# Gate-table one-hot construction: first-key rows factored into high and low digits and shared between the vector and GpSimd engines

A Trainium2 kernel in raw Bass, reviewed for correctness before it was run.

## The reference

~~~python
import math
import jax, jax.numpy as jnp
from jax import lax
import numpy as np
D_MODEL = 1024
BATCH = 1
SEQ = 1024
DEPTH = 1
CHUNK = 64
POOL_WIDTH = 512
POOL_WINDOWS = (2, 4, 8, 16)
POOL_GROUPS = len(POOL_WINDOWS)
POOL_GROUP_DIM = POOL_WIDTH // POOL_GROUPS
HEAD_DIM = 64
N_Q_HEADS = 8
N_KV_HEADS = 2
GQA_GROUP = N_Q_HEADS // N_KV_HEADS
WINDOW = 128
WINDOW_CHUNKS = WINDOW // CHUNK
ROPE_THETA = 500000.0
ROT_DIM = HEAD_DIM // 4
Q_WIDTH = N_Q_HEADS * HEAD_DIM
KV_WIDTH = N_KV_HEADS * HEAD_DIM
IN_WIDTH = POOL_WIDTH + Q_WIDTH + 2 * KV_WIDTH + 2 * D_MODEL
SPLITS = (POOL_WIDTH,
          POOL_WIDTH + Q_WIDTH,
          POOL_WIDTH + Q_WIDTH + KV_WIDTH,
          POOL_WIDTH + Q_WIDTH + 2 * KV_WIDTH,
          POOL_WIDTH + Q_WIDTH + 2 * KV_WIDTH + D_MODEL)
PEER_HEADS = 8
PEER_QDIM = 256
PEER_HALF = PEER_QDIM // 2
N_KEYS = 128
N_EXPERTS = N_KEYS * N_KEYS
PEER_TOPK = 16
PEER_BLOCK = 128
EPS = 1e-6
kernel_name = "chunk_causal_pool_swa_peer_hybrid"
def rms_norm(x, g):
    xf = x.astype(jnp.float32)
    r = lax.rsqrt(jnp.mean(xf * xf, axis=-1, keepdims=True) + EPS)
    return (xf * r * g.astype(jnp.float32)).astype(x.dtype)
def rope_tables(seq):
    pos = jnp.arange(seq, dtype=jnp.float32)
    inv = ROPE_THETA ** (-jnp.arange(0, ROT_DIM, 2, dtype=jnp.float32) / ROT_DIM)
    ang = pos[:, None] * inv[None, :]
    return jnp.cos(ang)[:, None, :], jnp.sin(ang)[:, None, :]
def apply_partial_rope(t, cos, sin):
    tf = t.astype(jnp.float32)
    half = ROT_DIM // 2
    r1, r2, rest = tf[..., :half], tf[..., half:ROT_DIM], tf[..., ROT_DIM:]
    out = jnp.concatenate([r1 * cos - r2 * sin, r2 * cos + r1 * sin, rest], axis=-1)
    return out.astype(t.dtype)
def pool_mixer(p, w_grp, scale):
    B, S, _ = p.shape
    pf = p.astype(jnp.float32)
    cs = jnp.concatenate([jnp.zeros((B, 1, POOL_WIDTH), jnp.float32),
                          jnp.cumsum(pf, axis=1)], axis=1)
    t = jnp.arange(S)
    outs = []
    for g, w in enumerate(POOL_WINDOWS):
        sl = slice(g * POOL_GROUP_DIM, (g + 1) * POOL_GROUP_DIM)
        c = cs[..., sl]
        lo = jnp.maximum(t + 1 - w, 0)
        cnt = (t + 1 - lo).astype(jnp.float32)[None, :, None]
        mean = (c[:, t + 1] - c[:, lo]) / cnt
        pooled = (mean - pf[..., sl]).astype(p.dtype)
        outs.append(jnp.einsum('bsc,cd->bsd', pooled, w_grp[g]))
    return jnp.concatenate(outs, axis=-1) * scale
def window_attention(q, k, v, sinks):
    B, S = q.shape[:2]
    n_c = S // CHUNK
    qc = q.reshape(B, n_c, CHUNK, N_KV_HEADS, GQA_GROUP, HEAD_DIM)
    kc = k.reshape(B, n_c, CHUNK, N_KV_HEADS, HEAD_DIM)
    vc = v.reshape(B, n_c, CHUNK, N_KV_HEADS, HEAD_DIM)
    pad = ((0, 0), (1, 0), (0, 0), (0, 0), (0, 0))
    kb = jnp.concatenate([jnp.pad(kc[:, :-1], pad), kc], axis=2)
    vb = jnp.concatenate([jnp.pad(vc[:, :-1], pad), vc], axis=2)
    scores = jnp.einsum('bcqhgd,bckhd->bchgqk', qc, kb).astype(jnp.float32)
    scores = scores * (1.0 / math.sqrt(HEAD_DIM))
    key_slot = jnp.arange(WINDOW_CHUNKS * CHUNK)
    valid = (key_slot[None, :] >= CHUNK) | (jnp.arange(n_c)[:, None] > 0)
    scores = jnp.where(valid[None, :, None, None, None, :], scores, -1e30)
    sink = sinks.astype(jnp.float32).reshape(N_KV_HEADS, GQA_GROUP)
    sink = jnp.broadcast_to(sink[None, None, :, :, None, None], scores.shape[:-1] + (1,))
    probs = jax.nn.softmax(jnp.concatenate([scores, sink], axis=-1), axis=-1)[..., :-1]
    out = jnp.einsum('bchgqk,bckhd->bcqhgd', probs.astype(v.dtype), vb)
    return out.reshape(B, S, Q_WIDTH)
def peer_layer(h, w_q, keys_1, keys_2, expert_down, expert_up):
    B, S, D = h.shape
    T = B * S
    ht = h.reshape(T, D)
    q = (ht @ w_q).reshape(T, PEER_HEADS, PEER_QDIM)
    s1 = jnp.einsum('thd,kd->thk', q[..., :PEER_HALF], keys_1).astype(jnp.float32)
    s2 = jnp.einsum('thd,kd->thk', q[..., PEER_HALF:], keys_2).astype(jnp.float32)
    v1, i1 = lax.top_k(s1, PEER_TOPK)
    v2, i2 = lax.top_k(s2, PEER_TOPK)
    cand = (v1[..., :, None] + v2[..., None, :]).reshape(T, PEER_HEADS, PEER_TOPK * PEER_TOPK)
    vals, ci = lax.top_k(cand, PEER_TOPK)
    e_idx = (jnp.take_along_axis(i1, ci // PEER_TOPK, axis=-1) * N_KEYS
             + jnp.take_along_axis(i2, ci % PEER_TOPK, axis=-1))
    gates = jax.nn.softmax(vals, axis=-1)
    n_blk = T // PEER_BLOCK
    def block(args):
        hb, eb, gb = args
        u = jnp.take(expert_down, eb, axis=0)
        act = jax.nn.gelu(jnp.einsum('td,thkd->thk', hb, u).astype(jnp.float32))
        wv = (gb * act).astype(expert_up.dtype)
        vv = jnp.take(expert_up, eb, axis=0)
        return jnp.einsum('thk,thkd->td', wv, vv)
    y = lax.map(block, (ht.reshape(n_blk, PEER_BLOCK, D),
                        e_idx.reshape(n_blk, PEER_BLOCK, PEER_HEADS, PEER_TOPK),
                        gates.reshape(n_blk, PEER_BLOCK, PEER_HEADS, PEER_TOPK)))
    return y.reshape(B, S, D).astype(h.dtype)
def setup_inputs(seed: int = 0) -> dict:
    key = jax.random.key(seed)
    ks = jax.random.split(key, 17)
    f32 = jnp.float32
    n = lambda k, shape: jax.random.normal(k, shape, f32)
    return {
        "x": n(ks[0], (BATCH, SEQ, D_MODEL)),
        "g_mix": 1.0 + 0.02 * n(ks[1], (DEPTH, D_MODEL)),
        "w_in": n(ks[2], (DEPTH, D_MODEL, IN_WIDTH)) * D_MODEL ** -0.5,
        "w_pool_grp": n(ks[3], (DEPTH, POOL_GROUPS, POOL_GROUP_DIM, POOL_GROUP_DIM)) * POOL_GROUP_DIM ** -0.5,
        "pool_scale": 1.0 + 0.02 * n(ks[4], (DEPTH, POOL_WIDTH)),
        "attn_sinks": 0.5 * n(ks[5], (DEPTH, N_Q_HEADS)),
        "w_branch_pool": n(ks[6], (DEPTH, POOL_WIDTH, D_MODEL)) * POOL_WIDTH ** -0.5,
        "w_branch_attn": n(ks[7], (DEPTH, Q_WIDTH, D_MODEL)) * Q_WIDTH ** -0.5,
        "w_out": n(ks[8], (DEPTH, D_MODEL, D_MODEL)) * D_MODEL ** -0.5,
        "g_ffn": 1.0 + 0.02 * n(ks[9], (DEPTH, D_MODEL)),
        "w_peer_q": n(ks[10], (DEPTH, D_MODEL, PEER_HEADS * PEER_QDIM)) * D_MODEL ** -0.5,
        "peer_keys_1": n(ks[11], (DEPTH, N_KEYS, PEER_HALF)) * PEER_HALF ** -0.5,
        "peer_keys_2": n(ks[12], (DEPTH, N_KEYS, PEER_HALF)) * PEER_HALF ** -0.5,
        "expert_down": n(ks[13], (DEPTH, N_EXPERTS, D_MODEL)) * D_MODEL ** -0.5,
        "expert_up": n(ks[14], (DEPTH, N_EXPERTS, D_MODEL)) * PEER_HEADS ** -0.5,
        "g_final": 1.0 + 0.02 * n(ks[15], (D_MODEL,)),
    }
def reference(x, g_mix, w_in, w_pool_grp, pool_scale, attn_sinks, w_branch_pool,
              w_branch_attn, w_out, g_ffn, w_peer_q, peer_keys_1, peer_keys_2,
              expert_down, expert_up, g_final):
    B, S, _ = x.shape
    cos, sin = rope_tables(S)
    for l in range(DEPTH):
        h = rms_norm(x, g_mix[l])
        z = h @ w_in[l]
        p, q, k, v, gate_pool, gate_attn = jnp.split(z, SPLITS, axis=-1)
        q = apply_partial_rope(q.reshape(B, S, N_Q_HEADS, HEAD_DIM), cos, sin)
        k = apply_partial_rope(k.reshape(B, S, N_KV_HEADS, HEAD_DIM), cos, sin)
        v = v.reshape(B, S, N_KV_HEADS, HEAD_DIM)
        y_pool = pool_mixer(p, w_pool_grp[l], pool_scale[l]) @ w_branch_pool[l]
        y_attn = window_attention(q, k, v, attn_sinks[l]) @ w_branch_attn[l]
        merged = jax.nn.sigmoid(gate_pool) * y_pool + jax.nn.sigmoid(gate_attn) * y_attn
        x = x + merged @ w_out[l]
        x = x + peer_layer(rms_norm(x, g_ffn[l]), w_peer_q[l], peer_keys_1[l],
                           peer_keys_2[l], expert_down[l], expert_up[l])
    return rms_norm(x, g_final)
_drawn_inputs = setup_inputs
def setup_inputs(seed=0):
    import zlib
    import numpy as np
    out = dict(_drawn_inputs(seed))
    spreads = {}
    factors = {'g_mix': 2.83, 'pool_scale': 9.47, 'attn_sinks': 64.0, 'g_final': 23.536, 'g_ffn': 22.391}
    for name, (base, spread) in spreads.items():
        noise = np.random.default_rng([zlib.crc32(name.encode()), seed]).standard_normal(out[name].shape)
        drawn = base * np.exp(spread * noise) if base else spread * noise
        out[name] = __import__('jax').numpy.asarray(drawn.astype(out[name].dtype))
    for name, factor in factors.items():
        out[name] = (out[name] * factor).astype(out[name].dtype)
    return out
~~~

## The kernel before

This version passed the check below.

Parts that the change does not touch are left out, as marked.

~~~python
from contextlib import ExitStack
import concourse.bass as bass
from concourse import mybir
import numpy as np
P = 128
D = 1024
KD = D // P
T = 1024
TG = 512
NG = T // TG
TT = TG // P
NBLK = T // P
POOL_W = 512
NPOOL = 4
PAD = 16
NH = 8
HD = 64
CH = 64
PH = 8
NK = 128
NPAIR = NK // 2
TOPK = 16
NSEL = PH * TOPK
EPS = 1e-6
DB = 3
ND = NBLK - DB
DT = ND * P
LEAD = (TT - DB) * P
DENSE = [*range(TT, NBLK), *range(DB, TT)]
SPLIT = ((0, 2), (2, ND))
HALF_ROW = TOPK // 2
NCAND = TOPK + (HALF_ROW - 1) * HALF_ROW + HALF_ROW
NEG_BIG = -3.4028234e38
NBANK = 8
RING = 3
# ... lines 36 to 39 left out
ALU = mybir.AluOpType
ACT = mybir.ActivationFunctionType
AX = mybir.AxisListType
TILES = ([("p", j) for j in range(NPOOL)] + [("k",), ("v",)] + [("q", j) for j in range(4)]
# ... lines 44 to 46 left out
NTILE = len(TILES)
TILE = {tile: i for i, tile in enumerate(TILES)}
C_IDENT = 0
C_PERM = C_IDENT + P
C_IOTA = C_PERM + P
NCONST = C_IOTA + P
NMASK = P + TG
V_GMIX, V_GFFN, V_PSCALE = 0, KD, 2 * KD
V_SINK = V_PSCALE + NPOOL
NVEC = V_SINK + NH
R_COS, R_SIN, R_CNT = 0, TG, 2 * TG
NROPE = R_CNT + NPOOL * PAD
PRE = list(range(4, NPAIR, 10))
NPRE = 2 * len(PRE)
LAST = NG * NTILE + NPRE
EARLY = [("gp", 0), ("ga", 0), ("gp", 1), ("ga", 1)]
EARLY_BEHIND = {0: EARLY[2], 2: EARLY[3]}
LATE = {0: 4, 2: 5, 4: 6, 6: 7}
FIRST_LATE = min(LATE.values())
LOOKUPS = {1: (4, 0), 2: (4, 1), 3: (5, 0), 4: (5, 1), 5: (6, 0), 6: (6, 1), 7: (7, 0)}
# ... lines 67 to 93 left out
JOBS = mixer_jobs()
NORMS = [(g, n) for g in range(NG) for n in range(2)]
ROOTS = {norm: ((0,), (1,), (2,), (3,)) for norm in NORMS}
ROOTS[0, 0] = ((0, 1), (2, 3))
ROOTS[1, 0] = ((0, 1, 2, 3),)
SCALES = {norm: ("dve", "dve", "act", "both") for norm in NORMS}
# ... lines 100 to 107 left out
SPLIT_OUT = KD - RING
NJ = len(JOBS)
NJ += -NJ % NBANK
def mixer(nc, io, scr):
    with ExitStack() as ctx:
        room = (nc.sbuf_base + 31) // 32 * 32
        taken = [0]
        def place(name, shape, dt=F32, at=None):
            size = 4
            for n in shape[1:]:
# ... lines 118 to 124 left out
        def sem(name):
            return ctx.enter_context(nc.semaphore(name))
        banks = [ctx.enter_context(nc.psum_tensor(f"bank{i}", [P, 512], F32)) for i in range(NBANK)]
# ... lines 128 to 303 left out
        def part_scaled(engine, g, n, t):
# ... lines 305 to 307 left out
            return slice(0, D // 2) if engine == "act" else slice(D // 2, D)
        def by_tile(ap):
            return ap.rearrange("p (t c) -> p t c", t=TT)
        def wait_job(eng, g, *job):
# ... lines 312 to 385 left out
        def _(pe):
            pe.sem_inc(job_full, NJ)
            pe.wait_ge(consts_in, 16 * 2)
            for g in range(NG):
# ... lines 390 to 399 left out
                def term(out, a, b, c, d, first, last):
                    nc.tensor.matmul(out, a, c, start=first, stop=False)
                    nc.tensor.matmul(out, a, d, start=False, stop=False)
                    return nc.tensor.matmul(out, b, c, start=False, stop=last)
                def project(job, tile, half=None):
                    out = by_tile(begin(*job)[:])
                    w_hi, w_lo = weights(*tile)
# ... lines 407 to 586 left out
        def _(act):
            made = [0]
            def tile_high(to):
                while made[0] < min(to, LAST):
                    n = made[0]
                    act.wait_ge(tile_in[n % RING], 16 * (n // RING + 1))
                    if n >= RING:
                        wait_used(act, n - RING)
                    nc.scalar.activation(whi[:, n % RING], raw[:, n % RING], ACT.Copy).then_inc(w_high, 1)
                    made[0] += 1
            def squares(t, to):
# ... lines 598 to 609 left out
            def turned(g, n, ks=range(KD)):
                for k in ks:
                    job = ("xT2" if n else "xT", k)
                    wait_job(act, g, *job)
                    gain = vecs[:, (V_GFFN if n else V_GMIX) + k:(V_GFFN if n else V_GMIX) + k + 1]
                    nc.scalar.activation(hT[:, k, 0:TT], by_tile(bank(*job)[:]), ACT.Copy, scale=gain).then_inc(hT_ready, 1)
                    if n and g == 0:
                        nc.scalar.activation(h32[:, k], bank(*job)[:, TG - LEAD:], ACT.Copy, scale=gain).then_inc(h32_ready, 1)
            def keep_raw(g, i, *job):
                wait_job(act, g, *job)
                if i >= 2:
                    act.wait_ge(roped, g * 5 + i - 1)
                nc.scalar.activation(zr[:, i % 2], bank(*job)[:], ACT.Copy).then_inc(raw_ready, 1)
            def gates_exp(g):
                act.wait_ge(garg_ready, g + 1)
# ... lines 625 to 638 left out
            act.wait_ge(mask_in, 16)
            nc.scalar.activation(mask[:], mask_in_f32[:], ACT.Copy).then_inc(mask_ready, 1)
            act.wait_ge(zeroed, 1)
            for g in range(NG):
# ... lines 643 to 645 left out
                for j in range(NPOOL):
                    wait_job(act, g, "p", j)
                    if g and j == 0:
                        act.wait_ge(carried, 2 * g)
                    nc.scalar.activation(pT[:, j, PAD:], bank("p", j)[:], ACT.Copy).then_inc(p_ready, 1)
                    after("p", j)
                keep_raw(g, 0, "k")
                after("k")
                wait_job(act, g, "v")
                if g:
                    act.wait_ge(vT_kept, g)
                nc.scalar.activation(vT[:, 0:CH], vT_end[:], ACT.Copy).then_inc(vT_begun, 1)
                nc.scalar.activation(vT[:, CH:], bank("v")[:], ACT.Copy)
                act.wait_ge(vT_begun, g + 1)
                nc.scalar.activation(vT_end[:], bank("v")[:, TG - CH:], ACT.Copy).then_inc(vT_kept, 1)
                after("v")
                for j in range(4):
                    keep_raw(g, 1 + j, "q", j)
                    after("q", j)
                    if j == 0:
                        for c in range(2):
                            wait_job(act, g, "vT", c)
                            nc.scalar.activation(v[:, c].rearrange("p t c -> p (t c)"), bank("vT", c)[:], ACT.Copy).then_inc(v_ready, 1)
                def expon(t):
                    act.wait_ge(m_ready, g * TT + t + 1)
# ... lines 671 to 682 left out
                def keep_early(t):
                    wait_job(act, g, *EARLY[t])
                    nc.scalar.activation(sg[:, t // 2, t % 2], bank(*EARLY[t])[:], ACT.Copy).then_inc(early_kept, 1)
                    after(*EARLY[t])
                keep_early(0)
# ... lines 688 to 690 left out
                for t in range(TT):
# ... lines 692 to 695 left out
                    nc.scalar.activation(yaT[:, :, t * P:(t + 1) * P],
                                         bank("pv", t)[:].rearrange("p (j c) -> p j c", j=4), ACT.Copy).then_inc(yaT_ready, 1)
                    if t + 2 < TT:
                        expon(t + 2)
                    if t in EARLY_BEHIND:
                        keep_early(EARLY.index(EARLY_BEHIND[t]))
                def merge_high(m):
                    act.wait_ge(merged, g * KD + m + 1)
                    if m == KD // 2:
                        act.wait_ge(pooled_ready, (g + 1) * NPOOL)
                        if g + 1 < NG:
                            act.wait_ge(carried, 2 * g + 2)
                    nc.scalar.activation(mhi(m), sg[:, m % 2, 0], ACT.Copy).then_inc(m_high, 1)
                for m in range(KD):
                    for i, n in enumerate(("gp", "ga")):
# ... lines 711 to 740 left out
                def keep_q(n):
                    wait_job(act, g, "pq", n)
                    if n >= 4:
                        wait_job(act, g, "ss", n - 4)
                    nc.scalar.activation(qd[:, n % 4], bank("pq", n)[:], ACT.Copy).then_inc(qd_ready, 1)
                    after("pq", n)
                more = g + 1 < NG
                keep_q(0)
                for n in range(2 * PH):
# ... lines 750 to 754 left out
                    nc.scalar.activation(s12[n // 4][:, n // 2 % 2, n % 2].rearrange("p t c -> p (t c)"), bank("ss", n)[:],
                                         ACT.Copy).then_inc(ss_ready, 1)
                    if more and n == 7:
                        for t in range(TT):
# ... lines 759 to 766 left out
                    if not more and n == 7:
                        act.wait_ge(lead_in, 64)
                        nc.scalar.activation(hT[:, :, TT], x[:, 0].rearrange("p (k n) -> p k n", k=KD),
                                             ACT.Copy).then_inc(lead_high, 1)
                if more:
                    turned(g + 1, 0)
# ... lines 773 to 782 left out
            for n in range(0, 3 * DT, 512):
                act.wait_ge(sel_turned, n // 512 + 1)
                size = min(512, 3 * DT - n)
                nc.scalar.activation(flat[:, n:n + size], banks[n // 512][:, 0:size], ACT.Copy).then_inc(sel_kept, 1)
        @block.gpsimd
        def _(pool):
# ... lines 789 to 793 left out
            def tile_low(to):
                while made[0] < min(to, LAST):
                    n = made[0]
                    pool.wait_ge(w_high, n + 1)
                    nc.gpsimd.tensor_tensor(wlo[:, n % RING], raw[:, n % RING], whi[:, n % RING].bitcast(F32),
                                            ALU.subtract).then_inc(w_low, 1)
                    made[0] += 1
            def pool_mean(g, j):
# ... lines 802 to 810 left out
                link(nc.gpsimd.tensor_scalar(src[:, PAD:], src[:, PAD:], 1.0 / (2 << j), None, ALU.mult))
                nc.gpsimd.tensor_tensor(pooled[:, j], src[:, PAD:], pT[:, j, PAD:], ALU.subtract).then_inc(pooled_ready, 1)
                pool.wait_ge(pooled_ready, g * NPOOL + j + 1)
            def choose(g, hd, i, between=None):
                cols = slice(hd * TOPK, (hd + 1) * TOPK)
                of = hits if g + 1 == NG or hd < FIRST_LATE else hits_late
# ... lines 817 to 834 left out
                link(nc.gpsimd.tensor_tensor(scaled, scaled, sel[:, 1, :, cols], ALU.add))
                nc.gpsimd.tensor_copy(eidx[:, :, cols], scaled).then_inc(chosen, 1)
                pool.wait_ge(chosen, g * PH + hd + 1)
            def keep_choice(g):
# ... lines 839 to 844 left out
            nc.gpsimd.memset(kT[:, 0:CH], 0.0)
            nc.gpsimd.memset(vT_end[:], 0.0).then_inc(zeroed, 1)
            pool.wait_ge(rinv_ready, roots_until(0, 0, 1))
            nc.gpsimd.tensor_scalar(h[:, 1], x[:, 1], rinv[:, 1:2], None, ALU.mult).then_inc(h_by["pool"], 1)
            for g in range(NG):
                first = g * NTILE
# ... lines 851 to 866 left out
                for m in range(KD):
# ... lines 868 to 875 left out
                    if m == 1 and g + 1 < NG:
                        wait_job(pool, g, "pv", TT - 1)
                        nc.gpsimd.tensor_copy(carry[:], pT[:, :, TG:TG + PAD]).then_inc(carried, 1)
                        nc.gpsimd.tensor_copy(kT[:, 0:CH], kT[:, TG:TG + CH]).then_inc(carried, 1)
                if g:
                    through("out", 4)
# ... lines 882 to 886 left out
                if g + 1 == NG:
                    for hd in range(PH):
                        choose(g, hd, 0)
                        tile_low(made[0] + 1)
                        if hd == 2:
                            pool.wait_ge(lead_high, 1)
                            nc.gpsimd.tensor_tensor(*(v.rearrange("p (k n) -> p k n", k=KD) for v in (hlo[:, TT], x[:, 0])),
                                                    hT[:, :, TT].bitcast(F32), ALU.subtract).then_inc(lead_low, 1)
                        choose(g, hd, 1)
                        tile_low(made[0] + 2)
# ... lines 897 to 908 left out
        def _(dve):
# ... lines 910 to 931 left out
            def scaled(g, n, t):
                dve.wait_ge(rinv_ready, roots_until(g, n, t))
                ds = part_scaled("dve", g, n, t)
                nc.vector.tensor_scalar(h[:, t, ds], x[:, t, ds], rinv[:, t:t + 1], None, ALU.mult).then_inc(h_by["dve"], 1)
            def turned_low(g, n, k):
                job = ("xT2" if n else "xT", k)
# ... lines 938 to 941 left out
                nc.vector.scalar_tensor_tensor(out=hlo[:, 0:TT, k * P:(k + 1) * P], in0=by_tile(bank(*job)[:]), scalar=gain,
                                               in1=hT[:, k, 0:TT].bitcast(F32), op0=ALU.mult, op1=ALU.subtract).then_inc(hT_low, 1)
            def top16(chains):
                def step(op, first):
# ... lines 946 to 957 left out
            def top_keys(g, hd, values, places):
                dve.wait_ge(ss_ready, g * 2 * PH + 2 * hd + 2)
                for ts in ((0, 1), (2, 3)):
                    top16([(s12[hd // 2][:, hd % 2, i, t], smask[:, 2 * (t % 2) + i], values[:, t, i], places[:, i, t])
                           for t in ts for i in range(2)])
            def top_pairs(g, hd, values, places, to, low_parts=None):
                cols = slice(hd * TOPK, (hd + 1) * TOPK)
                a, b = values[:, :, 0], values[:, :, 1]
# ... lines 966 to 997 left out
                for i in range(2):
                    nc.vector.tensor_tensor(to[i][:], cijf[:, i].rearrange("p t k -> p (t k)").unsqueeze(2)
                                            .to_broadcast([P, TT * TOPK, TOPK]),
                                            iota.unsqueeze(1).to_broadcast([P, TT * TOPK, TOPK]),
                                            ALU.is_equal).then_inc(hit_ready, 1)
            def last_choice(i):
                hit = hits[i][:].rearrange("p (t k) j -> p t k j", t=TT)
                dve.wait_ge(hit_ready, (NG * PH - 1) * 2 + i + 1)
                link(nc.vector.tensor_tensor(hit, hit, itopf[:, i].unsqueeze(2).to_broadcast([P, TT, TOPK, TOPK]), ALU.mult))
                nc.vector.tensor_reduce(sel[:, i, :, (PH - 1) * TOPK:], hit, AX.X, ALU.add).then_inc(last_chosen, 1)
            def gates_start():
                by_head = gate[:].rearrange("p t (h k) -> p t h k", h=PH)
                link(nc.vector.tensor_copy(gsm[:], by_head[:, :, :, 0]))
                nc.vector.tensor_tensor(by_head, by_head, gsm[:].unsqueeze(3).to_broadcast([P, TT, PH, TOPK]),
                                        ALU.subtract).then_inc(garg_ready, 1)
            def gates_end(g):
                by_head = gate[:].rearrange("p t (h k) -> p t h k", h=PH)
                dve.wait_ge(gexp_ready, g + 1)
                link(nc.vector.tensor_reduce(gsm[:], by_head, AX.X, ALU.add))
                link(nc.vector.reciprocal(gsm[:], gsm[:]))
                nc.vector.tensor_tensor(by_head, by_head, gsm[:].unsqueeze(3).to_broadcast([P, TT, PH, TOPK]),
                                        ALU.mult).then_inc(topk_done, 1)
                dve.wait_ge(topk_done, g + 1)
# ... lines 1021 to 1029 left out
            for g in range(NG):
                more = g + 1 < NG
                dve.wait_ge(rope_in, 16 * (g + 1))
                if g:
                    dve.wait_ge(carried, 2 * g)
                else:
                    dve.wait_ge(zeroed, 1)
                for i in range(5):
# ... lines 1038 to 1040 left out
                    link(nc.vector.tensor_tensor(rot[:, 1], bank("rot", i)[:], rope[:, R_SIN:R_SIN + TG], ALU.mult))
                    to = q4[:, i - 1] if i else kT[:, CH:]
                    nc.vector.tensor_tensor(to, rot[:, 0], rot[:, 1], ALU.add).then_inc(roped, 1)
                    dve.wait_ge(roped, g * 5 + i + 1)
                sink = vecs[:, V_SINK:V_SINK + NH]
                def maxima(t):
# ... lines 1047 to 1053 left out
                    link(nc.vector.scalar_tensor_tensor(out=mx, in0=mx, scalar=HD ** -0.5, in1=sink, op0=ALU.mult, op1=ALU.max))
                    mark(nc.vector.tensor_scalar(negm, mx, -1.0, None, ALU.mult))
                    nc.vector.tensor_tensor(sarg, sink, mx, ALU.subtract).then_inc(m_ready, 1)
                    dve.wait_ge(m_ready, g * TT + t + 1)
                def ya_low(t):
                    dve.wait_ge(yaT_ready, g * TT + t + 1)
                    ts = slice(t * P, (t + 1) * P)
                    nc.vector.tensor_tensor(yalo[:, :, ts], bank("pv", t)[:].rearrange("p (j c) -> p j c", j=4),
                                            yaT[:, :, ts].bitcast(F32), ALU.subtract).then_inc(yaT_low, 1)
                def shares(t):
                    for kv in range(2):
# ... lines 1065 to 1068 left out
                        part = pr_of(t, kv)
                        nc.vector.tensor_tensor(part, part, den[:, of].unsqueeze(2).to_broadcast([P, 4, P]),
                                                ALU.mult).then_inc(pr_ready, 1)
                maxima(0)
                maxima(1)
                shares(0)
                for t in range(TT):
# ... lines 1076 to 1082 left out
                    nc.vector.scalar_tensor_tensor(out=yplo[:, t], in0=bank("grp", t)[:],
                                                   scalar=vecs[:, V_PSCALE + t:V_PSCALE + t + 1],
                                                   in1=ypT[:, t].bitcast(F32), op0=ALU.mult, op1=ALU.subtract).then_inc(yp_low, 1)
                    ya_low(t)
                    if t + 2 < TT:
                        maxima(t + 2)
                def merge_low(m):
                    dve.wait_ge(m_high, g * KD + m + 1)
                    nc.vector.tensor_tensor(mlo[:, m], sg[:, m % 2, 0], mhi(m).bitcast(F32), ALU.subtract).then_inc(m_low, 1)
                for m in range(KD):
                    for i, n in enumerate(("bp", "ba")):
# ... lines 1094 to 1126 left out
                norm_start(g, 1, (0,))
                finish_norm(0)
                norm_start(g, 1, (1,))
                add_mixed(2)
                finish_norm(1)
                norm_start(g, 1, (2,))
                finish_norm(2)
                add_mixed(3)
                norm_start(g, 1, (3,))
                finish_norm(3)
                for k in range(KD):
                    turned_low(g, 1, k)
                if g == 0:
                    dve.wait_ge(late_in, 16 * 3)
                    for t in range(TT):
                        wait_scaled(dve, g, 1, t)
                    dve.wait_ge(x2_out, 16 * TT)
                    for b in range(DB):
                        nc.vector.scalar_tensor_tensor(out=x[:, b], in0=x[:, b], scalar=rinv[:, b:b + 1], in1=gffn[:],
                                                       op0=ALU.mult, op1=ALU.mult).then_inc(h2_ready, 1)
                dve.wait_ge(pooled_ready, (g + 1) * NPOOL)
                if g:
                    dve.wait_ge(choice_out, 64 * g)
                for hd in range(PH):
                    if more and hd == 2:
                        norm_start(g + 1, 0, range(TT))
                    if more and hd >= FIRST_LATE:
                        top_keys(g, hd, vlate[hd - FIRST_LATE], ilate[hd - FIRST_LATE])
                    else:
                        top_keys(g, hd, vtop, itop)
                        if more and hd == 2:
                            dve.wait_ge(h2_ready, DB)
                            norm_end(g + 1, 0, range(TT))
                        last = more and hd == FIRST_LATE - 1
                        top_pairs(g, hd, vtop, itop, hits, g + 1 if last else None)
            gates_start()
            last_choice(0)
            gates_end(NG - 1)
            last_choice(1)
    return {"const": const, "cols": cols, "at_hot": end_choice + 4 * 3 * DT, "gate": gate_all, "hT": hT, "hlo": hlo, "end_h": end_h, "end_choice": end_choice}
TC = 64
NTC = DT // TC
QUADS = TC // 4
SOON = 8
SPLIT_AHEAD = 16
def gate_table(nc, io, scr, kept, late):
    ROH = 4
    NQUAD = NTC * QUADS
    const, cols = kept["const"], kept["cols"]
    chunk_out, first_out = late["chunk_out"], late["first_out"]
    with ExitStack() as ctx:
        def sem(name):
            return ctx.enter_context(nc.semaphore(name))
        hot = nc.alloc_sbuf_tensor_at("hot", [P, ROH, 2, 4, P], F32, offset=kept["at_hot"])
        assert kept["at_hot"] + ROH * 2 * 4 * P * 4 <= late["split_at"]
        out = nc.alloc_sbuf_tensor_at("t_out", [P, 2, NPAIR, 2, TC], F32, offset=late["out_at"])
        banks = [ctx.enter_context(nc.psum_tensor(f"tbank{i}", [P, 512], F32)) for i in range(ROH)]
        iota = ctx.enter_context(nc.psum_tensor("tiota", [P, P], F32))[:]
        iota_ready = sem("t_iota_ready")
        hot_ready, hot_weighed = sem("hot_ready"), sem("hot_weighed")
        quad_done, quad_kept = sem("quad_done"), sem("quad_kept")
        block = ctx.enter_context(nc.Block())
        @block.sync
        def _(sp):
            late["first_loads"](sp)
            for c in range(NTC):
                sp.wait_ge(quad_kept, QUADS * (c + 1))
                dst = scr["table"][:, :, c].rearrange("q p n -> p q n")
                src = out[:, c % 2].rearrange("p q e t -> p q (e t)")
                if c == NTC - 1:
                    sp.dma_start(dst[:, 0:SOON], src[:, 0:SOON]).then_inc(first_out, 16)
                    dst, src = dst[:, SOON:], src[:, SOON:]
                sp.dma_start(dst, src).then_inc(chunk_out[c % 2], 16)
        @block.tensor
        def _(pe):
            for u in range(NQUAD):
                pe.wait_ge(hot_weighed, u + 1)
                if u >= ROH:
                    pe.wait_ge(quad_kept, u - ROH + 1)
                for t in range(4):
                    ins = nc.tensor.matmul(banks[u % ROH][:, t * P:(t + 1) * P], hot[:, u % ROH, 1, t],
                                           hot[:, u % ROH, 0, t], start=True, stop=True)
                ins.then_inc(quad_done, 1)
        @block.scalar
        def _(act):
            nc.scalar.activation(iota, const[:, C_IOTA:C_IOTA + P], ACT.Copy).then_inc(iota_ready, 1)
            for u in range(NQUAD):
                c, t = u // QUADS, u % QUADS * 4
                if t == 0 and c >= 2:
                    act.wait_ge(chunk_out[c % 2], 16 * (c // 2))
                if u + SPLIT_AHEAD == NQUAD:
                    act.wait_ge(late["tdown_in"][0], 16)
                    nc.scalar.activation(late["tdown_hi"][:, 0], late["tdown"][:, 0], ACT.Copy).then_inc(late["down_high"], 1)
                act.wait_ge(quad_done, u + 1)
                nc.scalar.activation(out[:, c % 2].rearrange("p q e t -> p t (q e)")[:, t:t + 4],
                                     banks[u % ROH][:].rearrange("p (t i) -> p t i", t=4), ACT.Copy).then_inc(quad_kept, 1)
        @block.vector
        def _(dve):
            dve.wait_ge(iota_ready, 1)
            for u in range(NQUAD):
                if u >= ROH:
                    dve.wait_ge(quad_done, u - ROH + 1)
                of = cols[:, 0:3:2, 4 * u:4 * u + 4]
                nc.vector.tensor_tensor(hot[:, u % ROH], iota.unsqueeze(1).unsqueeze(1).to_broadcast([P, 2, 4, P]),
                                        of.unsqueeze(3).to_broadcast([P, 2, 4, P]), ALU.is_equal).then_inc(hot_ready, 1)
        @block.gpsimd
        def _(pool):
            for u in range(NQUAD):
                pool.wait_ge(hot_ready, u + 1)
                of = cols[:, 1, 4 * u:4 * u + 4]
                nc.gpsimd.tensor_tensor(hot[:, u % ROH, 0], hot[:, u % ROH, 0], of.unsqueeze(2).to_broadcast([P, 4, P]),
                                        ALU.mult).then_inc(hot_weighed, 1)
            pool.wait_ge(late["down_high"], 1)
            nc.gpsimd.tensor_tensor(late["tdown_lo"][:, 0], late["tdown"][:, 0], late["tdown_hi"][:, 0].bitcast(F32),
                                    ALU.subtract).then_inc(late["down_low"], 1)
RU = 8
VAR_BEHIND, ROOT_BEHIND, RINV_BEHIND, APPLY_BEHIND = 1, 3, 5, 7
LAST_ROOTS = ((0, 1, 2), (3, 4))
BY_POOL = 3
ROWS = [(kind, b, k) for b in range(DB) for kind in ("dot", "up")
        for k in range(NSEL)]
NROW = len(ROWS)
def row_at(kind, b, k):
    return ROWS.index((kind, b, k))
SHARE = [3 if p + 1 in PRE or p + 1 == NPAIR else 10 if p else 6 for p in range(NPAIR)]
def rows_of_pair(p):
    a, b = (sum(SHARE[:n]) * NROW // sum(SHARE) for n in (p, p + 1))
    return range(a, b)
def parts(rows, shares):
    cut = [len(rows) * sum(shares[:i]) // sum(shares) for i in range(len(shares) + 1)]
    return [rows[a:b] for a, b in zip(cut, cut[1:])]
def places_of_experts(nc, io, scr, kept, ctx):
    taken = [kept["end_h"]]
    def sb(name, shape, dt=F32):
        at = taken[0]
        size = 4
        for n in shape[1:]:
            size *= n
        taken[0] += (size + 31) // 32 * 32
        assert taken[0] <= nc.sbuf_usable_end, taken[0] - nc.sbuf_usable_end
        return nc.alloc_sbuf_tensor_at(name, shape, dt, offset=at)
    def sem(name):
        return ctx.enter_context(nc.semaphore(name))
    late = {}
    late["w"] = sb("w", [P, 2, DT])
    late["act"], late["stat"] = sb("e_act", [P, DB, NSEL]), sb("e_stat", [P, 5, ND + 1])
    by_parity = ("gates", [P, NTC, 2, TC], F32), ("w_hi", [P, 2, DT], F32R), ("w_lo", [P, 2, DT], F32R), (
        "tup_hi", [P, 2, D], F32R), ("tup_lo", [P, 2, D], F32R)
    for name, shape, dt in by_parity:
        late[name] = [sb(f"{name}0", shape, dt)]
    late["split_at"] = taken[0]
    late["tdown_hi"], late["tdown_lo"] = sb("tdown_hi", [P, 2, D], F32R), sb("tdown_lo", [P, 2, D], F32R)
    late["down_high"], late["down_low"] = sem("down_high"), sem("down_low")
    late["out_at"] = taken[0]
    late["up"] = sb("up", [P, RU, D])
    for name, shape, dt in by_parity:
        late[name] += [sb(f"{name}1", shape, dt)]
    late["gfin"] = sb("gfin", [P, D])
    assert taken[0] >= late["out_at"] + 4 * 2 * NPAIR * 2 * TC
    for name, shape, dt in (("idx", [P, DB, NSEL], I32), ("gate", [P, DB, NSEL], F32), ("x2", [P, D], F32), ("h2", [P, D], F32),
                            ("tdown", [P, 2, D], F32), ("tup", [P, 2, D], F32), ("y", [P, ND, D], F32)):
        late[name] = sb(f"e_{name}", shape, dt)
    for name in ("idx", "gate", "x2", "h2", "gfin", "y"):
        late[f"{name}_in"] = sem(f"e_{name}_in")
    late["chunk_out"], late["first_out"] = [sem(f"chunk_out{i}") for i in range(2)], sem("first_out")
    for name in ("tdown", "tup"):
        late[f"{name}_in"] = [sem(f"{name}_in{i}") for i in range(2)]
    def first_loads(sp):
        for q in range(2):
            sp.dma_start(late["tdown"][:, q], io["downT"][q]).then_inc(late["tdown_in"][q], 16)
        for q in range(2):
            sp.dma_start(late["tup"][:, q], io["up"][q * P:(q + 1) * P]).then_inc(late["tup_in"][q], 16)
        sp.dma_start(late["idx"][:], scr["eidx"][0:DB].rearrange("t p n -> p t n")).then_inc(late["idx_in"], 16)
        sp.dma_start(late["gate"][:], scr["gate"][0:DB].rearrange("t p n -> p t n")).then_inc(late["gate_in"], 16)
        for t, b in enumerate(DENSE):
            sp.dma_start(late["y"][:, t], scr["x2"][b]).then_inc(late["y_in"], 16)
        sp.dma_start(late["h2"][:], scr["h2"][0]).then_inc(late["h2_in"], 16)
        sp.dma_start(late["x2"][:], scr["x2"][0]).then_inc(late["x2_in"], 16)
    late["first_loads"] = first_loads
    return late
def normal(p):
    return p - sum(n < p for n in PRE)
def halves(p, q, half=1):
    return 2 * (2 * p + q) + half + 1
def experts(nc, io, scr, kept, late):
    h2T_hi, h2T_lo = kept["hT"], kept["hlo"]
    up, gates, w, w_hi, w_lo = (late[n] for n in ("up", "gates", "w", "w_hi", "w_lo"))
    tdown, tdown_hi, tdown_lo, tup, tup_hi, tup_lo = (late[n] for n in ("tdown", "tdown_hi", "tdown_lo", "tup", "tup_hi", "tup_lo"))
    idx, act_of, gate_of, stat, x2, h2, gfin, y = (late[n] for n in ("idx", "act", "gate", "stat", "x2", "h2", "gfin", "y"))
    idx_in, gate_in, x2_in, h2_in, gfin_in, y_in, tdown_in, tup_in = (
        late[f"{n}_in"] for n in ("idx", "gate", "x2", "h2", "gfin", "y", "tdown", "tup"))
    chunk_out, first_out = late["chunk_out"], late["first_out"]
    with ExitStack() as ctx:
        def sem(name):
            return ctx.enter_context(nc.semaphore(name))
        abank = ctx.enter_context(nc.psum_tensor("abank", [P, 2, 512], F32))
        ybank = [ctx.enter_context(nc.psum_tensor(f"ybank{i}", [P, 512], F32)) for i in range(4)]
        acc = ctx.enter_context(nc.psum_tensor("acc", [P, D], F32))
# ... lines 1325 to 1348 left out
        def weight_place(p, q, half):
            return down_out(half) if p else w[:, q, SPLIT[half][0] * P:SPLIT[half][1] * P]
        block = ctx.enter_context(nc.Block())
        @block.sync
        def _(sp):
# ... lines 1354 to 1358 left out
            def load_pre(p, q):
                read = PRE.index(p) and PRE[PRE.index(p) - 1]
                sp.wait_ge(gl_ready if read else w_low, halves(read, q))
                sp.dma_start(w[:, q], scr["pre"][2 * PRE.index(p) + q]).then_inc(pre_in[q], 16)
            def load_tup(p, q):
# ... lines 1364 to 1407 left out
            for t in range(ND):
# ... lines 1409 to 1411 left out
                if t < BY_POOL:
                    sp.wait_ge(normed_pool, t + 1)
                else:
                    sp.wait_ge(normed, DB + t - BY_POOL + 1)
                sp.dma_start(io["out"][DENSE[t]], y[:, t]).then_inc(y_out, 16)
            sp.wait_ge(out_done, 16 * DB)
            sp.wait_ge(y_out, 16 * ND)
        @block.gpsimd
        def _(pool):
            def gather(n):
                kind, b, k = ROWS[n]
                if n >= RU:
                    pool.wait_ge(row_used, n - RU + 1)
                nc.gpsimd.indirect_dma_start(up[:, n % RU], None, io["up" if kind == "up" else "down"],
                                             bass.IndirectOffsetOnAxis(idx[:, b, k:k + 1], 0)).then_inc(up_in[n % RU], 16)
            def down_rest(p, q):
                if p in PRE:
                    return
                pool.wait_ge(down_high, 2 * normal(p) + q + 1)
                nc.gpsimd.tensor_tensor(tdown_lo[:, q], tdown[:, q], tdown_hi[:, q].bitcast(F32), ALU.subtract).then_inc(down_low, 1)
            def up_rest(p, q):
                pool.wait_ge(up_high, 2 * p + q + 1)
                nc.gpsimd.tensor_tensor(tup_lo[p % 2][:, q], tup[:, q], tup_hi[p % 2][:, q].bitcast(F32),
                                        ALU.subtract).then_inc(up_low, 1)
            down_rest(0, 1)
            for q in range(2):
# ... lines 1438 to 1459 left out
            for t in range(BY_POOL):
                pool.wait_ge(y_scaled, t + 1)
                if t == 0:
                    pool.wait_ge(gfin_in, 16)
                nc.gpsimd.tensor_tensor(y[:, t], y[:, t], gfin[:], ALU.mult).then_inc(normed_pool, 1)
        @block.tensor
        def _(pe):
# ... lines 1467 to 1509 left out
        def _(act):
            def down_high_of(p, q):
# ... lines 1512 to 1514 left out
                if p:
                    act.wait_ge(a_ready, halves(normal(p) - 1, q))
                nc.scalar.activation(tdown_hi[:, q], tdown[:, q], ACT.Copy).then_inc(down_high, 1)
            def up_high_of(p, q):
                act.wait_ge(tup_in[q], 16 * (p + 1))
                if p >= 2:
                    act.wait_ge(y_ready, 2 * ND * (p - 1))
                if p == 1:
                    act.wait_ge(chunk_out[1], 16 * (NTC // 2))
                nc.scalar.activation(tup_hi[p % 2][:, q], tup[:, q], ACT.Copy).then_inc(up_high, 1)
            def expert_gelu(p, q, half):
                cols = slice(SPLIT[half][0] * P, SPLIT[half][1] * P)
# ... lines 1527 to 1535 left out
            def weights_high(p, q, half):
                cols = slice(SPLIT[half][0] * P, SPLIT[half][1] * P)
                act.wait_ge(w_ready, halves(p, q, half))
                if p >= 2:
                    act.wait_ge(y_ready, 2 * ND * (p - 1))
                nc.scalar.activation(w_hi[p % 2][:, q, cols], weight_place(p, q, half), ACT.Copy).then_inc(w_high, 1)
            def keep_h2(b):
                act.wait_ge(h2_in, 16 * (b + 1))
                if b:
                    act.wait_ge(acc_read, b)
                nc.scalar.activation(h2_row[:], h2[:], ACT.Copy).then_inc(h2_kept, 1)
            def root(c, at):
                act.wait_ge(var_ready, c + 1)
# ... lines 1549 to 1595 left out
            def scaled(t):
                act.wait_ge(rinv_ready, 1)
                nc.scalar.activation(y[:, t], y[:, t], ACT.Copy, scale=stat[:, 3, t:t + 1]).then_inc(y_scaled, 1)
            junk = [tdown[:, 0], tdown[:, 1], tup[:, 0], tup[:, 1], h2[:]]
            act.wait_ge(down_low, 2 * normal(NPAIR))
# ... lines 1601 to 1613 left out
        def _(dve):
# ... lines 1615 to 1619 left out
            def row(n):
# ... lines 1621 to 1629 left out
                if k == 0:
# ... lines 1631 to 1634 left out
                    dve.wait_ge(wts_ready, b + 1)
                    nc.vector.tensor_scalar(acc[:], src, act_of[:, b, 0:1], None, ALU.mult).then_inc(row_used, 1)
                else:
                    dve.wait_ge(row_used, n)
# ... lines 1639 to 1688 left out
            def weights_rest(p, q, half):
                cols = slice(SPLIT[half][0] * P, SPLIT[half][1] * P)
                dve.wait_ge(w_high, halves(p, q, half))
                nc.vector.tensor_tensor(w_lo[p % 2][:, q, cols], weight_place(p, q, half), w_hi[p % 2][:, q, cols].bitcast(F32),
                                        ALU.subtract).then_inc(w_low, 1)
            def add_y(p, t):
                n = ND * p + t
# ... lines 1696 to 1763 left out
def build(nc, io):
    scr = {n: nc.dram_tensor(f"all_{n}", shape, dt, kind="Internal").ap() for n, shape, dt in (
# ... lines 1766 to 1784 left out
def constants():
# ... lines 1786 to 1800 left out
    for base in (0, HD):
        table[0, base:base + rot] = np.tile(np.cos(ang).T, (2, 1))
        table[1, base:base + rot] = np.tile(np.sin(ang).T, (2, 1))
# ... lines 1804 to 1824 left out
def kernel(**inputs):
# ... lines 1826 to 1829 left out
    io = {n: nc.dram_tensor(f"in_{n}", a.shape, F32, kind="ExternalInput").ap() for n, a in arrays.items()}
    io["out"] = nc.dram_tensor("out", (NBLK, P, D), F32, kind="ExternalOutput").ap()
# ... lines 1832 to 1835 left out
~~~

## The change

The gate table needs, for each token, a gate-weighted one-hot row of the first key and a plain one-hot row of the second. The change splits the first key into a multiple of 8 and a remainder, builds small 16-wide and 8-wide one-hots per group of 40 tokens, folds the gate into the 8-wide one, and forms each 128-wide row as an outer product. GpSimd makes four of every five products and VectorE the fifth, so VectorE compares only the second key at full width. The new scratch goes into space that the expert phase claims later, and the ScalarE evacuation now writes runs of four contiguous tokens.

~~~diff
--- before.py
+++ after.py
@@ -1168,8 +1168,17 @@
 NTC = DT // TC
 QUADS = TC // 4
 SOON = 8
 SPLIT_AHEAD = 16
+HIGHS, LOWS = 16, 8
+QG, QV = 10, 5
+TQ, TV = 4 * QG, 4 * QV
+def by_vector(u):
+    return u % QV == QV - 1
+def of_vector(u):
+    return (u + 1) // QV
+def of_pool(u):
+    return u + 1 - of_vector(u)
 def gate_table(nc, io, scr, kept, late):
     ROH = 4
     NQUAD = NTC * QUADS
     const, cols = kept["const"], kept["cols"]
@@ -1177,14 +1186,25 @@
     with ExitStack() as ctx:
         def sem(name):
             return ctx.enter_context(nc.semaphore(name))
         hot = nc.alloc_sbuf_tensor_at("hot", [P, ROH, 2, 4, P], F32, offset=kept["at_hot"])
-        assert kept["at_hot"] + ROH * 2 * 4 * P * 4 <= late["split_at"]
+        at_digits = kept["at_hot"] + ROH * 2 * 4 * P * 4
+        digits = nc.alloc_sbuf_tensor_at("digits", [P, 2, DT], F32, offset=at_digits)
+        assert at_digits + 2 * DT * 4 <= late["split_at"] and NQUAD % QG == 0
+        whole = nc.alloc_sbuf_tensor_at("whole", [P, DT], U32, offset=late["free_at"])
+        high_hot = nc.alloc_sbuf_tensor_at("high_hot", [P, 2, TQ, HIGHS], F32, offset=late["free_at"] + 4 * D)
+        low_hot = nc.alloc_sbuf_tensor_at("low_hot", [P, 2, TQ, LOWS], F32, offset=late["free_at"] + 4 * D + 4 * 2 * TQ * HIGHS)
         out = nc.alloc_sbuf_tensor_at("t_out", [P, 2, NPAIR, 2, TC], F32, offset=late["out_at"])
         banks = [ctx.enter_context(nc.psum_tensor(f"tbank{i}", [P, 512], F32)) for i in range(ROH)]
-        iota = ctx.enter_context(nc.psum_tensor("tiota", [P, P], F32))[:]
+        tiota = ctx.enter_context(nc.psum_tensor("tiota", [P, 512], F32))
+        iota = tiota[:, 0:P]
+        low_raw = tiota[:, P:P + TQ * LOWS].rearrange("p (t b) -> p t b", b=LOWS)
+        thigh = ctx.enter_context(nc.psum_tensor("thigh", [P, 2, QG // QV, 4, HIGHS], F32))
         iota_ready = sem("t_iota_ready")
-        hot_ready, hot_weighed = sem("hot_ready"), sem("hot_weighed")
+        digits_ready, split_ready = sem("digits_ready"), sem("split_ready")
+        low_ready, high_ready = sem("low_ready"), sem("high_ready")
+        first_by_pool, first_by_vector = sem("first_by_pool"), sem("first_by_vector")
+        second_ready = sem("second_ready")
         quad_done, quad_kept = sem("quad_done"), sem("quad_kept")
         block = ctx.enter_context(nc.Block())
         @block.sync
         def _(sp):
@@ -1199,9 +1219,13 @@
                 sp.dma_start(dst, src).then_inc(chunk_out[c % 2], 16)
         @block.tensor
         def _(pe):
             for u in range(NQUAD):
-                pe.wait_ge(hot_weighed, u + 1)
+                pe.wait_ge(second_ready, u + 1)
+                if by_vector(u):
+                    pe.wait_ge(first_by_vector, of_vector(u))
+                else:
+                    pe.wait_ge(first_by_pool, of_pool(u))
                 if u >= ROH:
                     pe.wait_ge(quad_kept, u - ROH + 1)
                 for t in range(4):
                     ins = nc.tensor.matmul(banks[u % ROH][:, t * P:(t + 1) * P], hot[:, u % ROH, 1, t],
@@ -1217,26 +1241,77 @@
                 if u + SPLIT_AHEAD == NQUAD:
                     act.wait_ge(late["tdown_in"][0], 16)
                     nc.scalar.activation(late["tdown_hi"][:, 0], late["tdown"][:, 0], ACT.Copy).then_inc(late["down_high"], 1)
                 act.wait_ge(quad_done, u + 1)
-                nc.scalar.activation(out[:, c % 2].rearrange("p q e t -> p t (q e)")[:, t:t + 4],
-                                     banks[u % ROH][:].rearrange("p (t i) -> p t i", t=4), ACT.Copy).then_inc(quad_kept, 1)
+                nc.scalar.activation(out[:, c % 2].rearrange("p q e t -> p (q e) t")[:, :, t:t + 4],
+                                     banks[u % ROH][:].rearrange("p (t i) -> p i t", t=4), ACT.Copy).then_inc(quad_kept, 1)
         @block.vector
         def _(dve):
+            split = [0]
+            def link(ins):
+                split[0] += 1
+                ins.then_inc(split_ready, 1)
+                dve.wait_ge(split_ready, split[0])
+            def digits_of(at):
+                link(nc.vector.tensor_copy(whole[:, at], cols[:, 0, at]))
+                link(nc.vector.tensor_scalar(whole[:, at], whole[:, at], LOWS - 1, None, ALU.bitwise_and))
+                link(nc.vector.tensor_copy(digits[:, 1, at], whole[:, at]))
+                nc.vector.tensor_tensor(digits[:, 0, at], cols[:, 0, at], digits[:, 1, at], ALU.subtract).then_inc(digits_ready, 1)
+            def hots_of_digits(s):
+                def turns(ap):
+                    return ap.rearrange("p (h t) a -> p h t a", t=TV)
+                ts = slice(s * TQ, (s + 1) * TQ)
+                highs = iota[:, 0:P:LOWS].unsqueeze(1).unsqueeze(1)
+                of = turns(digits[:, 0, ts].unsqueeze(2).to_broadcast([P, TQ, HIGHS]))
+                dve.wait_ge(digits_ready, 2 if s else 1)
+                if s:
+                    dve.wait_ge(low_ready, s)
+                if s >= 2:
+                    dve.wait_ge(first_by_pool, of_pool(QG * (s - 1) - 1))
+                    dve.wait_ge(first_by_vector, of_vector(QG * (s - 1) - 1))
+                link(nc.vector.tensor_tensor(low_raw, iota[:, 0:LOWS].unsqueeze(1).to_broadcast([P, TQ, LOWS]),
+                                             digits[:, 1, ts].unsqueeze(2).to_broadcast([P, TQ, LOWS]), ALU.is_equal))
+                nc.vector.tensor_tensor(low_hot[:, s % 2], low_raw, cols[:, 1, ts].unsqueeze(2).to_broadcast([P, TQ, LOWS]),
+                                        ALU.mult).then_inc(low_ready, 1)
+                nc.vector.tensor_tensor(turns(high_hot[:, s % 2])[:, :, 0:TV - 4], highs.to_broadcast([P, QG // QV, TV - 4, HIGHS]),
+                                        of[:, :, 0:TV - 4], ALU.is_equal).then_inc(high_ready, 1)
+                nc.vector.tensor_tensor(thigh[:, s % 2], highs.to_broadcast([P, QG // QV, 4, HIGHS]),
+                                        of[:, :, TV - 4:], ALU.is_equal).then_inc(high_ready, 1)
             dve.wait_ge(iota_ready, 1)
+            digits_of(slice(0, TQ))
+            hots_of_digits(0)
             for u in range(NQUAD):
+                s, t = u // QG, u % QG * 4
+                if u == 2:
+                    digits_of(slice(TQ, DT))
+                if u % QG == QG // 2 and s + 1 < NQUAD // QG:
+                    hots_of_digits(s + 1)
                 if u >= ROH:
                     dve.wait_ge(quad_done, u - ROH + 1)
-                of = cols[:, 0:3:2, 4 * u:4 * u + 4]
-                nc.vector.tensor_tensor(hot[:, u % ROH], iota.unsqueeze(1).unsqueeze(1).to_broadcast([P, 2, 4, P]),
-                                        of.unsqueeze(3).to_broadcast([P, 2, 4, P]), ALU.is_equal).then_inc(hot_ready, 1)
+                of = cols[:, 2, 4 * u:4 * u + 4]
+                nc.vector.tensor_tensor(hot[:, u % ROH, 1], iota.unsqueeze(1).to_broadcast([P, 4, P]),
+                                        of.unsqueeze(2).to_broadcast([P, 4, P]), ALU.is_equal).then_inc(second_ready, 1)
+                if by_vector(u):
+                    dve.wait_ge(low_ready, s + 1)
+                    dve.wait_ge(high_ready, 2 * s + 2)
+                    nc.vector.tensor_tensor(hot[:, u % ROH, 0].rearrange("p t (a b) -> p t a b", b=LOWS),
+                                            thigh[:, s % 2, u % QG // QV].unsqueeze(3).to_broadcast([P, 4, HIGHS, LOWS]),
+                                            low_hot[:, s % 2, t:t + 4].unsqueeze(2).to_broadcast([P, 4, HIGHS, LOWS]),
+                                            ALU.mult).then_inc(first_by_vector, 1)
         @block.gpsimd
         def _(pool):
             for u in range(NQUAD):
-                pool.wait_ge(hot_ready, u + 1)
-                of = cols[:, 1, 4 * u:4 * u + 4]
-                nc.gpsimd.tensor_tensor(hot[:, u % ROH, 0], hot[:, u % ROH, 0], of.unsqueeze(2).to_broadcast([P, 4, P]),
-                                        ALU.mult).then_inc(hot_weighed, 1)
+                s, t = u // QG, u % QG * 4
+                if by_vector(u):
+                    continue
+                pool.wait_ge(low_ready, s + 1)
+                pool.wait_ge(high_ready, 2 * s + 1)
+                if u >= ROH:
+                    pool.wait_ge(quad_done, u - ROH + 1)
+                nc.gpsimd.tensor_tensor(hot[:, u % ROH, 0].rearrange("p t (a b) -> p t a b", b=LOWS),
+                                        low_hot[:, s % 2, t:t + 4].unsqueeze(2).to_broadcast([P, 4, HIGHS, LOWS]),
+                                        high_hot[:, s % 2, t:t + 4].unsqueeze(3).to_broadcast([P, 4, HIGHS, LOWS]),
+                                        ALU.mult).then_inc(first_by_pool, 1)
             pool.wait_ge(late["down_high"], 1)
             nc.gpsimd.tensor_tensor(late["tdown_lo"][:, 0], late["tdown"][:, 0], late["tdown_hi"][:, 0].bitcast(F32),
                                     ALU.subtract).then_inc(late["down_low"], 1)
 RU = 8
@@ -1275,8 +1350,9 @@
     for name, shape, dt in by_parity:
         late[name] = [sb(f"{name}0", shape, dt)]
     late["split_at"] = taken[0]
     late["tdown_hi"], late["tdown_lo"] = sb("tdown_hi", [P, 2, D], F32R), sb("tdown_lo", [P, 2, D], F32R)
+    late["free_at"] = late["split_at"] + 4 * D
     late["down_high"], late["down_low"] = sem("down_high"), sem("down_low")
     late["out_at"] = taken[0]
     late["up"] = sb("up", [P, RU, D])
     for name, shape, dt in by_parity:
~~~

## The check

The check is the build for the chip, then a run in the instruction-level simulator with its race detector on. The run must end, and the outputs must be finite and agree with the reference within bounds. The ways it can end:

A. it passes
B. a data race: two accesses to the same memory (SBUF, PSUM or DRAM) that nothing orders, a PSUM bank conflict among them
C. a semaphore race: a wait that different increments can meet, or an increment or clear that is not ordered with a wait and can change what the wait sees
D. deadlock or hang: instructions wait on each other for ever, whether the build finds the cycle, the simulator stops, or the run times out
E. NaN or inf turns up in an output or on the way
F. wrong values: finite, but they differ from the reference by more than the check allows
G. a read of memory that was never written or still holds another tile's data, or an access out of bounds
H. the build refuses the kernel: no space, an operand or instruction that the hardware rules do not allow, or a check of the builder such as low-precision accumulation
I. the chip stops the program with an error

## The review, before the run

Sizes: `DT` = 640, `NQUAD` = 160, 16 groups of `QG` = 10 quads, `TQ` = 40, `TV` = 20.

**Counts.** `of_vector(u)` is (u+1)//5 and `of_pool(u)` is the remainder. PE's waits at u = 3, 4, 5 are pool 4, vector 1, pool 5, which match the increments. `high_ready` rises twice per group; GpSimd waits for 2s+1 (`high_hot`) and VectorE for 2s+2 (`thigh`). `digits_ready` reaches 2 at u = 2, before group 1 is built at u = 5. Safe.

**`hot` ring.** Both writers of `hot[:, u % ROH]` are behind `quad_done >= u - ROH + 1`. That also proves the other engine's previous write finished, since PE waited for it. Safe.

**Double-buffered digit one-hots.** Rebuilding slot `s % 2` waits for `of_pool(QG * (s - 1) - 1)` = 8(s-1) and the vector count 2(s-1). These cover all readers of group s-2. `low_raw` is protected by `dve.wait_ge(low_ready, s)`. Safe.

**Deadlock.** At u = 10s+5, VectorE waits for products of group s-1. Their inputs and quad releases come from work already issued. No cycle.

**PSUM.** Four `tbank` banks, a full `tiota` bank (128 + 320 of 512 columns) and `thigh` make six banks. Only VectorE touches `tiota` after `iota_ready`. Each VectorE instruction has at most one PSUM input, as the Trainium skill's PSUM page requires. GpSimd operands are all in SBUF.

**Shapes and values.** `u % QG // QV` selects tokens 16–19 or 36–39, exactly the two blocks stored in `thigh`. Column a*8+b matches `"p t (a b) -> p t a b"`. The keys are exact small integers, so `bitwise_and` with 7 and the subtraction are exact. The new ScalarE view only changes the walk order.

**Space.** `digits` is guarded by an assert. `whole` takes 2560 bytes of `tdown_hi[:, 1]`, which this block does not write. ScalarE writes only `tdown_hi[:, 0]`, below `free_at`.

**Least trusted: `high_hot` over `tdown_lo`.**
- `high_hot` starts at `free_at + 4 * D` = `split_at` + 8192, which is the start of `tdown_lo`.
- GpSimd's last instruction writes `tdown_lo[:, 0]`, bytes 8192 to 12288.
- Slot 1 of `high_hot` starts at 10752 with 64 bytes per token, so tokens 0–23 of group 15 are overwritten. Those belong to quads 150–155.
- Quad 155 reads tokens 20–23, bytes 12032 to 12288, inside the written range. Quads 156–158 read beyond it.

The final write is preceded only by `pool.wait_ge(late["down_high"], 1)`. ScalarE issues that increment at u = 144, before it waits for quad 144, so it says nothing about quad 155.

GpSimd's last ring wait, at u = 158, is `quad_done >= 155`. That proves quads through 154, hence GpSimd products through 153. Nothing makes GpSimd wait for `first_by_pool` of quad 155. The read of `high_hot` and the write of `tdown_lo` are therefore ordered only by position in the same queue.

Elsewhere this kernel does not rely on queue position for a write after a read. ScalarE waits on `vT_begun` before rewriting `vT_end`. GpSimd waits on `pooled_ready` after its own subtraction. VectorE waits on its own `low_ready` and `first_by_vector` in this very change. That pattern suggests the detector demands a completion wait, and here it is missing. On the chip, each GpSimd core takes its share of successive instructions in order on the same partitions, so the values would probably be right; the exposure is to the detector. Waiting for `first_by_pool` to reach `of_pool(NQUAD - 1)` before the final subtraction would close it.

Chances: A 31, B 57, C 2, D 2, E 1, F 2, G 1, H 4, I 0.

Forecast: B

## The result

The version failed with a data race.

~~~text
RaceCondition: Single-core race (core 0)
WRITE(tdown_lo_9557) without proper synchronization with prior op READ(high_hot_9575) which is Pool instruction #488, but this WRITE is only synchronized with Pool instructions through #487.
Prior Instruction I-12131 :  PL TensorTensor wait:S[quad_done]>=152 out=[dt.float32@hot_9572_set+3072:[[4096, 128], [1, 512]]] in=[dt.float32@low_hot_9576_set+480:[[640, 128], [8, 4], [0, 16], [1, 8]], dt.float32@high_hot_9575_set+960:[[1280, 128], [1, 64], [0, 8]]] op=AluOpType.mult  update:S[first_by_pool]++1
Current Instruction I-12145 :  PL TensorTensor wait:S[down_high]>=1 out=[dt.float32r@tdown_lo_9557_set:[[2048, 128], [1, 1024]]] in=[dt.float32@e_tdown_9569_set:[[2048, 128], [1, 1024]], dt.float32@tdown_hi_9556_set:[[2048, 128], [1, 1024]]] op=AluOpType.subtract  update:S[down_low]++1
~~~

## The repair

A later version passed the same check. Against the failing version:

~~~diff
--- before.py
+++ after.py
@@ -1305,18 +1305,19 @@
                     continue
                 pool.wait_ge(low_ready, s + 1)
                 pool.wait_ge(high_ready, 2 * s + 1)
                 if u >= ROH:
                     pool.wait_ge(quad_done, u - ROH + 1)
                 nc.gpsimd.tensor_tensor(hot[:, u % ROH, 0].rearrange("p t (a b) -> p t a b", b=LOWS),
                                         low_hot[:, s % 2, t:t + 4].unsqueeze(2).to_broadcast([P, 4, HIGHS, LOWS]),
                                         high_hot[:, s % 2, t:t + 4].unsqueeze(3).to_broadcast([P, 4, HIGHS, LOWS]),
                                         ALU.mult).then_inc(first_by_pool, 1)
+            pool.wait_ge(first_by_pool, of_pool(NQUAD - 1))
             pool.wait_ge(late["down_high"], 1)
             nc.gpsimd.tensor_tensor(late["tdown_lo"][:, 0], late["tdown"][:, 0], late["tdown_hi"][:, 0].bitcast(F32),
                                     ALU.subtract).then_inc(late["down_low"], 1)
 RU = 8
 VAR_BEHIND, ROOT_BEHIND, RINV_BEHIND, APPLY_BEHIND = 1, 3, 5, 7
 LAST_ROOTS = ((0, 1, 2), (3, 4))
 BY_POOL = 3
 ROWS = [(kind, b, k) for b in range(DB) for kind in ("dot", "up")
         for k in range(NSEL)]
~~~

## Why

The change puts new scratch in space that the expert phase claims later, and GpSimd's last instruction in this block writes into that space.

**The overlap.** Take byte offsets from `late["split_at"]`.
- `tdown_hi` fills 0 to 8192, so `tdown_lo` starts at 8192, and `tdown_lo[:, 0]` covers 8192 to 12288.
- `late["free_at"] = late["split_at"] + 4 * D` is 4096, and `high_hot` is placed at `late["free_at"] + 4 * D`. It therefore also starts at 8192.
- `high_hot` is `[P, 2, TQ, HIGHS]`, 2560 bytes for each slot, so slot 1 starts at 10752 with 64 bytes per token.

**The read.** The message gives the earlier instruction as waiting for `S[quad_done]>=152`. The wait is `quad_done >= u - ROH + 1` with `ROH` = 4, so u = 155.
- The operand offsets agree. `high_hot`+960 is 640 for slot 1 plus token 20 times 16. `low_hot`+480 is 320 plus 20 times 8. `hot`+3072 is ring slot 3, and 155 % 4 = 3.
- Tokens 20 to 23 occupy bytes 12032 to 12288, the last 256 bytes of `tdown_lo[:, 0]`. GpSimd's later products, for u = 156 to 158, read beyond it.

**What the write had waited for.** Only `pool.wait_ge(late["down_high"], 1)` stands directly before the subtraction.
- ScalarE raises `down_high` in trip u = 144, where `u + SPLIT_AHEAD == NQUAD`, before it waits for that quad. It says nothing of quad 155.
- GpSimd's last ring wait, at u = 158, is `quad_done >= 155`, which proves quads 0 to 154. Quad 154 is made by VectorE, so the last GpSimd product proved finished is quad 153's.
- The next GpSimd product is quad 155's, and no wait on GpSimd's queue before the write covers it. The tool says the same: the read is Pool instruction #488, and the write is synchronized only through #487.

In the version before, the assert kept `hot` below `split_at`. The lines shown placed no scratch over `tdown_lo`, and `down_high` sufficed.

**The repair.** It adds one line, `pool.wait_ge(first_by_pool, of_pool(NQUAD - 1))`, before the `down_high` wait. `of_pool(159)` is 160 - 32 = 128, the number of products GpSimd makes, the last at u = 158. Each increment sits on its product, so the wait holds the subtraction until every read of `high_hot` has completed.

That cures the missing order; it does not hide the overlap. No other line changed, and the later version passed, so the remaining placement and counts satisfied the check.

The arithmetic suggests that 125, `of_pool(155)`, would be enough (not run). Moving `high_hot` clear of `tdown_lo[:, 0]` would also remove this pair (not run).

The evidence does not settle whether the simulator's values were wrong, because the run stopped at the race. It also does not show which code line #487 is; quad 153's product fits the waits.

## On a chip

Probably only the checker objects. The Trainium skill's GPSIMD Engine Reference says each core serves the same 16 partitions of every instruction and starts the next one when its share is finished, and here the read and the later write touch the same partitions with three more products between them. That is an inference from the page; no chip run is shown, and the stale data the page reports concerns a read of partitions that a different core wrote.

## The review in hindsight

The review was right, and named the exact pair. The deciding step was to put `high_hot` and `tdown_lo[:, 0]` on one byte scale and then ask which products GpSimd had waited for: "That proves quads through 154, hence GpSimd products through 153." It also noticed that the `down_high` increment comes too early to help, and that other engines in this kernel wait on their own semaphores before a rewrite. The tool's `quad_done` value and operand offsets confirm quad 155, and the fix it proposed is the line that was added.

One detail can be added. Tokens 0–23 do belong to quads 150–155, but `high_hot` tokens 16–19 are neither written nor read there, because quad 154 takes its high one-hot from `thigh`. The conclusion does not depend on it.

## What to carry to other kernels

When a change places scratch inside a buffer that a later step owns, compute the byte ranges and find the first write by the owner, including one at the tail of the same block. Then list what that writer has waited for and count which reader is the last one proved finished. Ring waits on a consumer lag by the ring's depth, so the last few reads may be uncovered. The race detector here did not accept order within the GpSimd queue as a substitute for a completion wait.
